# A change to a kernel

A Trainium2 kernel in raw Bass. Each change is traced through the code before it is run; then its result is given, and at the end why.

## The inputs

From the reference program:

~~~python
D_MODEL = 1024
BATCH = 1
SEQ = 256
DEPTH = 2
DEC_BATCH = 8
DEC_SEQ = 1
PAST_LEN = 256
PAGE_SIZE = 128
N_A_LAYERS = DEPTH // 2
N_B_LAYERS = DEPTH - N_A_LAYERS
N_DENSE = (DEPTH + 1) // 2
N_MOE = DEPTH // 2
GLA_HEADS = 4
GLA_KEY_DIM = D_MODEL // 2
GLA_VAL_DIM = D_MODEL
GLA_DK = GLA_KEY_DIM // GLA_HEADS
GLA_DV = GLA_VAL_DIM // GLA_HEADS
GLA_GATE_RANK = 16
GLA_GATE_NORM = 16.0
GLA_CHUNK = 64
GLA_IN_DIM = 2 * GLA_KEY_DIM + 2 * GLA_VAL_DIM + GLA_GATE_RANK
SB_HEADS = 16
SB_HEAD_DIM = D_MODEL // SB_HEADS
SB_QBLOCK = 128
SB_BIAS_INIT = -7.0
D_FF = 2816
N_EXPERTS = 8
TOP_K = 2
D_FF_EXPERT = 3584
EPS = 1e-6
kernel_name = "yoco_gla_stickbreaking_adaln_decoder_step"
~~~

The reference program's inputs, by name, type and shape:

~~~text
x_prompt: float32 [1, 256, 1024]
x_sample: float32 [8, 1, 1024]
cache_k: float32 [20, 128, 16, 64]
cache_v: float32 [20, 128, 16, 64]
state_gla: float32 [1, 8, 4, 128, 256]
page_table: int32 [8, 2]
c_prompt: float32 [1, 1024]
c_sample: float32 [8, 1024]
ada_w: float32 [2, 1024, 6144]
ada_b: float32 [2, 6144]
norm_mix: float32 [2, 1024]
norm_ffn: float32 [2, 1024]
gla_w_in: float32 [1, 1024, 3088]
gla_w_gate2: float32 [1, 16, 512]
gla_b_gate: float32 [1, 512]
gla_norm: float32 [1, 256]
gla_w_out: float32 [1, 1024, 1024]
kv_norm: float32 [1024]
kv_ada_w: float32 [1024, 2048]
kv_ada_b: float32 [2048]
kv_w: float32 [1024, 2048]
sb_w_q: float32 [1, 1024, 1024]
sb_b: float32 [1, 16]
sb_w_out: float32 [1, 1024, 1024]
ffn_w_gate_up: float32 [1, 1024, 5632]
ffn_w_down: float32 [1, 2816, 1024]
moe_w_router: float32 [1, 1024, 8]
moe_b_router: float32 [1, 8]
moe_w_gate_up: float32 [1, 8, 1024, 7168]
moe_w_down: float32 [1, 8, 3584, 1024]
final_norm: float32 [1024]
final_ada_w: float32 [1024, 2048]
final_ada_b: float32 [2048]
~~~

## The kernel

This version passes the check below. Parts that the changes do not touch are left out, as marked.

~~~python
from contextlib import ExitStack
import concourse.bass as bass
from concourse import mybir
ALU = mybir.AluOpType
ACT = mybir.ActivationFunctionType
AX = mybir.AxisListType
F32 = mybir.dt.float32
F32R = mybir.dt.float32r
U32 = mybir.dt.uint32
I32 = mybir.dt.int32
P = 128
D = 1024
KC = D // P
# ... lines 14 to 27 left out
FF, FE, NE = 2816, 3584, 8
# ... lines 29 to 39 left out
CAP = 96
ROUNDS = 3
OUT = D // (ROUNDS + 1)
ROUNDS_AT = (3, 3, 2, 3, 3, 3, 3, 2)
CAP_AT = [STRIP * r for r in ROUNDS_AT]
LIGHT = [p for p in range(len(ROUNDS_AT)) if ROUNDS_AT[p] == 2]
# ... lines 46 to 62 left out
FIRST_OF = [PART_OF.index(part) for part in PART_OF]
# ... lines 64 to 83 left out
    SLOT_AT.append(SLOT_AT[TILE_AT[STAYS[tile]]] if tile in STAYS else (SLOT_AT[-1] + 1) % RING if SLOT_AT else 0)
    BEFORE.append(max((n for n, s in enumerate(SLOT_AT[:-1]) if s == SLOT_AT[-1]), default=None))
BASE = SLOT_AT[-1] + 1
OLD_SLOTS = [(BASE + j) % RING for j in range(RING)]
LAST_IN = [max(n for n, s in enumerate(SLOT_AT) if s == slot) for slot in OLD_SLOTS]
HALVES = ((0, 512), (2048, 384))
HALF_TILES = 4
UP_TILES = 4 * HALF_TILES
DOWN_CHUNKS = (4, 4, 4, 4, 3, 3, 3, 3)
PER_E = UP_TILES + len(DOWN_CHUNKS)
EARLY_TILE = ("ada", 30)
# ... lines 95 to 101 stand in the diff
SPLIT = [t for t in STREAM if t[0] not in ("k_cache", "v_cache", "ada")]
UNIT_AT = {t: 4 * n for n, t in enumerate(SPLIT)}
LATE = [UNIT_AT[kind, 0] + m for kind in ("gla_in", "gla_out", "sb_out") for m in range(AHEAD)]
NU = 4 * len(SPLIT)
BLOCKS = ([("gla_in", i) for i in range(24)] + [("gla_out", i) for i in range(8)] + [("ffn_up", i) for i in range(44)]
          + [("ffn_down", i) for i in range(8)] + [("sb_q", i) for i in range(8)] + [("kv", i) for i in range(16)]
          + [("sb_out", i) for i in range(8)])
BLOCK_AT = {k: n for n, k in enumerate(BLOCKS)}
BY_ACT = ("gla_in", "kv", "sb_q")
NEVER = -1.0e30
ELSEWHERE = 1000.0
# ... lines 113 to 122 left out
def build(nc, A, O, cap=CAP):
    y_prompt, y_sample, k_prompt, v_prompt, gla_prompt, k_sample, v_sample, gla_sample = O
    ctx = ExitStack()
    with ctx:
# ... lines 127 to 156 left out
        before = sb("before", [P, P])
# ... lines 158 to 166 left out
        psum = ctx.enter_context(nc.psum_tensor("psum", [P, 8 * 512], F32))
        pb = [psum[:, i * 512:(i + 1) * 512] for i in range(8)]
        stages = ctx.enter_context(ExitStack())
        def st_sb(stage, name, shape, dt=F32):
            return stage.enter_context(nc.sbuf_tensor(name, shape, dt))
# ... lines 172 to 281 left out
        place = st_sb(over_h_tok, "place", [CAP, 2, TP])
        over_h_tok.close()
        h_tok = st_sb(stage, "h_tok", [P, TT, D])
        place_s = st_sb(stage, "place_s", [CAP, NE, NB])
        slot_m = st_sb(stage, "slot_m", [P, NE, TT])
        slot_no = st_sb(stage, "slot_no", [P, CAP])
        token_r = st_sb(stage, "token_r", [P, TT, 2], F32R)
        row_from = st_sb(stage, "row_from", [P, NE], U32)
        x_tok = st_sb(stage, "x_tok", [P, 2, D])
        e_ring += [st_sb(stage, "e_ring2", [P, TILE])] + [ring[slot] for slot in OLD_SLOTS]
        gathered = ExitStack()
        routing = ExitStack()
        picks = st_sb(routing, "picks", [P, NE * TT, CAP], F32R)
        routing.close()
        row_bc = st_sb(gathered, "row_bc", [P, 3, D])
        xe_rows = st_sb(gathered, "xe_rows", [CAP, D])
        xe = st_sb(gathered, "xe", [P, KC, CAP])
        at = st_sb(gathered, "at", [P, FEC, CAP])
        silu_e = st_sb(gathered, "silu_e", [P, ROUNDS * 512])
# ... lines 301 to 307 stand in the diff
        gathered.close()
# ... lines 309 to 315 stand in the diff
        gated = st_sb(stage, "gated", [P, 2, T])
        act_m = st_sb(stage, "act_m", [P, FEC, T])
        ytok = st_sb(stage, "ytok", [P, TT, D])
        stage.close()
        def sel(b):
            return ident[0:NB, b:b + 1].to_broadcast([NB, P])
        S = {}
        def named(*names):
            for n in names:
                S[n] = sem(n)
        named("consts", "c_zero", "small_loaded", "c_loaded", "x_loaded", "vec_turned", "vec_kept",
# ... lines 327 to 329 left out
              "hh_ready", "hsh_ready", "hsl_ready", "hl_ready", "kept_act", "kept_dve", "silu_done", "act_step", "dve_step",
              "r_done", "r_kept", "out_gates", "gate_done", "log_sig", "args_ready", "exps_ready", "decayed",
              "scores_done", "scores_kept",
              "v_turned", "v_kept", "o_done", "o_scaled", "o_root", "o_rstd", "u_done", "state_ready", "kvs_turned", "kvs_kept", "k_rows_ready",
              "q_pad_ready", "outer_done", "o_turned", "o_gated", "o_hi", "os_scaled", "os_turned",
              "s_updated", *(f"s0_moved{b}" for b in range(NB)),
              "os_done", "state_stored", "act_ready", "act_hi_ready", "kv_turned",
              "kv_kept", "kv_stored", "qs_turned", "qs_kept", "q_stored", *(f"q_row{i}_loaded" for i in range(Q_ROWS)),
              "att_consts", "bias_ready", "z_s_ready",
              "prod0_ready", "prod1_ready", "z_done", "soft_ready",
              "l_ready", "rc_done", "p_exp", "pv_done", "abs_s", "soft_s", "l_s", "rcs_done", "args_s",
# ... lines 341 to 347 stand in the diff
              "pair_done", "pair_silu", "pair_kept", "gated_ready", "down_done", "down_kept", "experts_done",
              "y_turned", "y_kept", "y_stored")
        for general, sparse in (("gateT_done", "once_turned"),
                             ("gateT_kept", "once_kept"),
                             ("gbc_done", "last_gains"),
                             ("gate_half_done", "y_g_kept"),
                             ("pair_done", "x_final"),
                             ("pair_silu", "root_final"),
                             ("pair_kept", "y_final"),
                             ("gated_ready", "back_turned"),
                             ("down_done", "ss_s"),
# ... lines 359 to 365 left out
        for early, late in (("c_loaded", "e_ring0_loaded"), ("x_loaded", "e_ring1_loaded"), ("vec_turned", "e_ring2_loaded")):
            S[late] = S[early]
# ... lines 368 to 388 left out
        def unit(v, kind, n, ks=4):
            k, c = {"ffn_down": (ks, P)}.get(kind, (KC, P))
# ... lines 391 to 412 left out
        def expert_cols(j, k, lo, n):
            width = 4 * HALVES[j // (2 * HALF_TILES)][1] if j < UP_TILES else D
            return e_ring[j % E_RING][:, k * width + lo:k * width + lo + n]
# ... lines 416 to 429 left out
        def _(eng):
# ... lines 431 to 433 left out
            def load(j, expert):
                i = j % PER_E
                if i < UP_TILES:
                    lo, width = HALVES[i // (2 * HALF_TILES)]
# ... lines 438 to 440 left out
                    src = up[expert, k * P:(k + n) * P, c:c + 4 * width]
                else:
                    n = DOWN_CHUNKS[i - UP_TILES]
                    lo = sum(DOWN_CHUNKS[:i - UP_TILES]) * P
                    width = OUT
                    src = down[expert, lo:lo + n * P, :]
                return (e_ring[j % E_RING][:, 0:n * 4 * width].rearrange("p (k c) -> p k c", k=n),
# ... lines 448 to 512 left out
        def _(eng):
# ... lines 514 to 595 left out
            for t, outs in ((0, (k_prompt, v_prompt)), (1, (k_prompt, v_prompt)), (2, (k_sample, v_sample))):
                for s, o in enumerate(outs):
# ... lines 598 to 626 left out
        def _(eng):
# ... lines 628 to 650 left out
            def ada_strips(i, half):
                whole = len(ADA_PARTS[PART_OF[i]]) > 1
                for g in range(STRIPS):
                    at = half * STRIPS + g
                    k = 2 * (i - FIRST_OF[i]) + half if whole else at
                    last = eng.matmul(part_bank(i)[g * STRIP:(g + 1) * STRIP, :], c_pad[:, k, :],
                                      cols8(slot("ada", i))[:, at, :], start=half == 0 and i == FIRST_OF[i],
                                      stop=half == 1 and i == LAST_OF[i], skip_group_check=True)
# ... lines 659 to 726 left out
            def project(kind, n_tiles, m, first=0, then=None):
                for i in range(first, n_tiles):
                    for js in ((0, 1, 2), (3,)) if i == 0 and m in (IN_FFN, IN_Q) else ((0,), (1,), (2,), (3,)):
# ... lines 730 to 732 left out
                        for k in range(KC):
                            if i == 0 and 0 in js:
                                if k == 0 and m in SHORT_IN:
                                    eng.wait_ge(S["hsl_ready"], SHORT_IN.index(m) + 1)
# ... lines 737 to 831 left out
            def outputs_s(b):
# ... lines 833 to 836 left out
                for g in range(GH):
                    last = eng.matmul(pb[4][g * STRIP:(g + 1) * STRIP, 0:DV], q_pad[:, g, b * STRIP:(b + 1) * STRIP],
                                      s0[b][:, g, :], start=b == 0, stop=b == NB - 1, skip_group_check=True)
# ... lines 840 to 848 left out
            project("gla_in", 6, IN_GLA, first=1, then=lambda i: i in AFTER_IN and AFTER_IN[i][0](*AFTER_IN[i][1:]))
# ... lines 850 to 881 left out
            for i in range(11):
# ... lines 883 to 885 left out
                project("ffn_up", i + 1, IN_FFN, first=i, then=behind_up)
# ... lines 887 to 925 left out
            def z_products(g):
# ... lines 927 to 930 left out
                for a in range(2):
                    eng.matmul(to[a][:, 0:384], sixty_fourth[:], bias_r[:, 2 * g + a:2 * g + a + 1].to_broadcast([P, 384]),
                               start=True, stop=False, skip_group_check=True)
                for a in range(2):
                    eng.matmul(to[a][:, 0:256].rearrange("p (s t) -> p s t", s=2), ident_r[:],
                               never[:].unsqueeze(1).to_broadcast([P, 2, P]), start=False, stop=False, skip_group_check=True)
                for n, (s, t) in enumerate(((0, 0), (1, 1), (0, 1))):
                    for a in range(2):
                        last = eng.matmul(to[a][:, n * P:(n + 1) * P], kvq[heads[a], g, s * P:(s + 1) * P],
                                          kvq[heads[a], 16 + g, t * P:(t + 1) * P], start=False, stop=True,
                                          skip_group_check=True)
                last.then_inc(S["z_done"], 1)
            def later_sums(g):
                eng.wait_ge(S["l_ready"], g + 1)
                lg = l_buf[:, g % 2, :, :]
                for a in range(2):
                    eng.matmul(pb[2 * (g % 2) + a][:, 0:384], neg_after[:], lg[:, a, :], start=False, stop=False,
                               skip_group_check=True)
                for a in range(2):
                    last = eng.matmul(pb[2 * (g % 2) + a][:, 256:384], neg_ones[:], lg[:, a, P:2 * P], start=False, stop=True,
                                      skip_group_check=True)
                last.then_inc(S["rc_done"], 1)
            def values(g):
# ... lines 954 to 958 left out
                for n, (s, t) in enumerate(((0, 0), (0, 1), (1, 1))):
                    for a in range(2):
                        last = eng.matmul(to[a][:, t * P:(t + 1) * P], kvtok[:, s, v[a]], pg[:, a, (0, 2, 1)[n] * P:((0, 2, 1)[n] + 1) * P],
                                          start=s == 0, stop=s == t, skip_group_check=True)
                last.then_inc(S["pv_done"], 1)
            def values_s(i):
# ... lines 965 to 969 left out
                for page in range(PAGES):
                    for g in range(STRIPS):
                        a, odd = g % 2, g // 2
                        lo = (odd * 2 + page) * D + a * 512
                        last = eng.matmul(pb[5][g * STRIP:(g + 1) * STRIP, :], zs[:, page, 2 * i + odd, :], vt[:, lo:lo + 512],
                                          start=page == 0, stop=page == PAGES - 1, skip_group_check=True)
                        if page == PAGES - 1:
                            last.then_inc(S["opv_done"], 1)
            def own_rows(i, done):
                eng.wait_ge(S["own_ready"], i + 1)
                eng.wait_ge(S["hl_ready"], IN_SB_OUT * KC + done)
                for j in range(4):
                    last = eng.matmul(rows_s.rearrange("p (a j) b -> p a j b", a=2)[:, :, j, 2 * i:2 * i + 2],
                                      own_v.rearrange("p h d -> p (h d)")[:, j * P:(j + 1) * P],
                                      sel_own.rearrange("p (a o) -> p a o", a=2), start=True, stop=True, skip_group_check=True)
# ... lines 985 to 993 left out
            for g in range(G + 1):
# ... lines 995 to 1007 left out
                if g == 1:
                    eng.wait_ge(S["l_s"], 1)
                    neg = pb[5][:, 0:P].rearrange("p (b h) -> p b h", b=NB), pb[5][:, P:2 * P].rearrange("p (b h) -> p b h", b=NB)
                    eng.matmul(neg[0], neg_after[:], ls[:, 0, :, :], start=True, stop=False, skip_group_check=True)
                    eng.matmul(neg[0], neg_ones[:], ls[:, 1, :, :], start=False, stop=True, skip_group_check=True)
                    eng.matmul(neg[1], neg_after[:], ls[:, 1, :, :], start=True, stop=True, skip_group_check=True).then_inc(S["rcs_done"], 1)
# ... lines 1014 to 1055 left out
            def find(e, bank):
                for t in range(TT):
                    last = eng.matmul(bank[0:CAP, 2 * e:2 * e + 2], picks[0:TOK[t], e * TT + t, :], token_r[0:TOK[t], t, :],
# ... lines 1059 to 1069 left out
            ada_turn(31)
            eng.wait_ge(S["most_ready"], 1)
            busiest = eng.value_load(most[0:1, 0:1], min_val=0, max_val=T)
            with eng.If(busiest <= cap):
                eng.wait_ge(S["last_gains"], 1)
                for n, row in enumerate((mod[:, GATE[FFN1]:GATE[FFN1] + KC, 0], gain[:, FINAL, :, 0],
                                         mod[:, SHIFT[FINAL]:SHIFT[FINAL] + KC, 0])):
                    last = eng.transpose(pb[2][0:KC, n * P:(n + 1) * P], row, ident[:])
                last.then_inc(S["once_turned"], 1)
                def turn_rows(bank0, n):
                    for a in range(2):
                        for k in range(4):
# ... lines 1082 to 1090 stand in the diff
                                              skip_group_check=True)
                    return last
                def rounds(outs, tokens, j, k, width, first, stop, opens):
                    for r in range(ROUNDS):
                        start = first and r in opens
                        w, rest = expert_cols(j, k, r * width, width), expert_cols(j, k, ROUNDS * width, width)
                        for g in range(ROUNDS):
                            strip = slice(g * STRIP, (g + 1) * STRIP)
                            eng.matmul(outs[r][strip, :], tokens[:, strip], w, start=start, stop=stop, skip_group_check=True)
                        last = eng.matmul(outs[r][CAP:P, :], tokens[:, r * STRIP:(r + 1) * STRIP], rest, start=start, stop=stop,
                                          skip_group_check=True)
                    return last
                def light_rounds(outs, tokens, j, k, width, first, stop):
                    for r in range(2):
                        for s in range(4):
                            w = expert_cols(j, k, (2 * r + s // 2) * width, width)
                            last = eng.matmul(outs[r][s * STRIP:(s + 1) * STRIP, :], tokens[:, s % 2 * STRIP:(s % 2 + 1) * STRIP], w,
                                              start=first and r == 0, stop=stop, skip_group_check=True)
                    return last
                def down_outs(e):
                    return [psum[:, Y_BANKS[e] * 512 + r * OUT:Y_BANKS[e] * 512 + (r + 1) * OUT] for r in range(ROUNDS_AT[e])]
# ... lines 1112 to 1120 left out
                def find_weights():
                    eng.wait_ge(S["gates_kept"], 1)
                    for e in range(NE):
                        for t in range(TT):
                            n = TOK[t]
                            last = eng.matmul(pb[5][0:CAP, e:e + 1], picks[0:n, e * TT + t, :].bitcast(F32), gate_tok[0:n, t, e:e + 1],
                                              start=t == 0, stop=t == TT - 1)
                    last.then_inc(S["weights_found"], 1)
                def spread_row(n):
                    if n == 0:
                        eng.wait_ge(S["weights_kept"], 1)
                    else:
                        eng.wait_ge(S["row_kept"], n)
                    for k in range(KC):
# ... lines 1135 to 1156 stand in the diff
                    eng.wait_ge(S["y_e_kept"], NE + 1)
                    for k in range(KC):
                        last = eng.matmul(pb[3][:, k * NB:(k + 1) * NB], y_e[0:n, k * P:(k + 1) * P], place_s[0:n, NE - 1, :],
                                          start=True, stop=True)
# ... lines 1161 to 1167 stand in the diff
                                          y_g[0:n, c * 512:(c + 1) * 512], start=True, stop=True)
                    last.then_inc(S["back_turned"], 1)
                turn_x()
                eng.wait_ge(S["expert_rows"], 16)
                turn_rows(6, CAP_AT[0])
                eng.wait_ge(S["once_kept"], 5)
                for e in range(NE):
                    eng.wait_ge(S["xe_act_kept"], e + 1)
                    eng.wait_ge(S["xe_dve_kept"], e + 1)
# ... lines 1177 to 1182 stand in the diff
                                eng.wait_ge(S["gate_up_kept"], 2 * e + half)
                            if tile == 0 and s == 1 and e + half == 0:
                                eng.wait_ge(S["rows_placed"], 6)
                            expert_landed(eng, e, j)
                            width = HALVES[half][1]
# ... lines 1188 to 1202 stand in the diff
                                if e in LIGHT:
                                    last = light_rounds(down_outs(e), at[:, c, :], j, k, OUT, c == 0, c == FEC - 1)
# ... lines 1205 to 1210 stand in the diff
                        if e == LIGHT[0] and j == WEIGHTS_AT:
# ... lines 1212 to 1221 stand in the diff
                eng.wait_ge(S["ss_s"], 1)
                eng.matmul(pb[4][:, 0:NB], ones[:], squares_s[:], start=True, stop=True).then_inc(S["sum_s"], 1)
                eng.wait_ge(S["hs_final"], 1)
                for k in range(KC):
                    last = eng.transpose(pb[5 + k // 4][0:NB, k % 4 * P:(k % 4 + 1) * P], h[:, k, TP:T], ident[:])
                last.then_inc(S["hs_turned"], 1)
            with eng.Else():
                eng.wait_ge(S["expert_rows"], 16)
                eng.wait_ge(S["down_kept"], 1)
                for t in range(TT):
                    n = TOK[t]
# ... lines 1233 to 1281 left out
        def _(eng):
# ... lines 1283 to 1287 left out
            def split(m, late=False):
# ... lines 1289 to 1296 left out
                if kind == "gla_out" and i == 0 and m % UNITS in S_UNITS:
                    eng.wait_ge(S[f"s0_moved{S0 + 2 * S_UNITS.index(m % UNITS)}"], 32)
# ... lines 1299 to 1315 left out
            def first_splits(kind, first=0):
                for m in range(first, AHEAD):
# ... lines 1318 to 1392 left out
            def split_during(kind, n_tiles, first=0):
                for u in range(4 * first, 4 * n_tiles):
# ... lines 1395 to 1571 left out
            with eng.If(busiest <= cap):
                def keep_rows(e, bank=3):
                    n = CAP_AT[e]
                    eng.wait_ge(S["xe_turned"], 2 * e + 1)
                    eng.copy(xe[:, 0:4, 0:n], pb[bank][:, 0:4 * CAP].rearrange("p (k c) -> p k c", k=4)[:, :, 0:n]).then_inc(S["xe_act_kept"], 1)
# ... lines 1577 to 1581 left out
                keep_rows(0, 6)
                def keep_row(n):
                    eng.wait_ge(S["row_spread"], n + 1)
                    eng.copy(row_bc[:, n, :].rearrange("p (b c) -> p b c", b=2), bank_pair(0)).then_inc(S["row_kept"], 1)
                def one_expert(e):
                    n = ROUNDS_AT[e]
                    for half in range(2):
                        width = HALVES[half][1]
                        if e == LIGHT[0] and half == 1:
                            for row in range(3):
                                keep_row(row)
                        eng.wait_ge(S["tile_used"], e * PER_E + (half * 2 + 1) * HALF_TILES)
                        if half == 1:
                            eng.wait_ge(S["gate_up_kept"], e * 2 + 1)
                        eng.activation(silu_e[:, 0:n * width].rearrange("p (r c) -> p r c", r=n),
                                       psum[:, 0:n * 512].rearrange("p (r c) -> p r c", r=n)[:, :, 0:width],
                                       ACT.Silu).then_inc(S["e_silu"], 1)
                def keep_last_columns(y):
                    for r in range(ROUNDS):
                        eng.copy(y[r * STRIP:(r + 1) * STRIP, ROUNDS * OUT:D], psum[CAP:P, 6 * 512 + r * OUT:6 * 512 + (r + 1) * OUT])
                def keep_first_columns(y):
                    eng.copy(y[0:CAP, 0:ROUNDS * OUT], psum[0:CAP, 6 * 512:6 * 512 + ROUNDS * OUT]).then_inc(S["y_e_kept"], 1)
                def keep_pieces(y, bank, odd):
                    n = 2 * STRIP
                    return eng.copy(y[0:n, :].rearrange("p (r s c) -> p r s c", r=2, s=2)[:, :, odd, :],
                                    pb[bank][odd * n:odd * n + n, :].rearrange("p (r c) -> p r c", r=2))
                eng.wait_ge(S["h_rows_sent"], 16 * TT)
                for e in range(NE - 1):
                    one_expert(e)
                    keep_rows(e + 1)
                    eng.wait_ge(S["tile_used"], e * PER_E + PER_E)
                    if e in LIGHT:
                        keep_pieces(y_of[e], Y_BANKS[e], 1)
                        keep_pieces(y_of[e], Y_BANKS[e], 0).then_inc(S["y_e_kept"], 1)
                    else:
                        keep_last_columns(y_of[e])
# ... lines 1618 to 1630 stand in the diff
                def put_out(t):
                    eng.wait_ge(S["y_final"], t + 1)
                    eng.dma_start(y_prompt[0, t * P:(t + 1) * P, :], x_tok[:, t, :]).then_inc(S["y_stored"], 16)
                root_of(0)
                root_of(1)
                put_out(0)
                eng.wait_ge(S["sum_s"], 1)
                eng.activation(squares_s[:], pb[4][:, 0:NB], ACT.Sqrt, bias=tiny[:], scale=1.0 / D).then_inc(S["root_s"], 1)
                put_out(1)
                eng.wait_ge(S["hs_turned"], 1)
                link(eng.copy(y_e[0:NB, :], psum[0:NB, 5 * 512:7 * 512]))
                eng.dma_start(y_sample.rearrange("b s d -> (b s) d"), y_e[0:NB, :]).then_inc(S["y_stored"], 16)
# ... lines 1643 to 1661 left out
        def _(eng):
# ... lines 1663 to 1667 left out
            def split(m, late=False):
# ... lines 1669 to 1673 left out
                if kind == "gla_out" and i == 0 and m % UNITS in S_UNITS:
                    eng.wait_ge(S[f"s0_moved{S0 + 2 * S_UNITS.index(m % UNITS) + 1}"], 32)
                eng.tensor_tensor(unit(w_lo, kind, m, ks), quarter(slot(kind, i), kind, m % 4, ks),
                                  unit(w_hi, kind, m, ks), ALU.subtract).then_inc(S["lo_ready"], 1)
            def first_splits(kind, first=0):
                for m in range(first, AHEAD):
# ... lines 1680 to 1754 left out
            eng.wait_ge(S["hsh_ready"], SHORT.index(MIX0) + 1)
# ... lines 1756 to 1765 left out
            def norm(m):
# ... lines 1767 to 1780 left out
                if m in SHORT:
                    for k in range(KC + 1):
                        if k < KC:
                            scale_short(m, k)
                        if k == 0:
                            eng.wait_ge(S["hsh_ready"], SHORT.index(m) + 1)
# ... lines 1787 to 1796 left out
            def split_during(kind, n_tiles, first=0):
                for u in range(4 * first, 4 * n_tiles):
# ... lines 1799 to 1963 left out
            for half in range(2):
                split_during("ffn_down", DOWN_ROWS * half + DOWN_ROWS - 1, first=DOWN_ROWS * half)
# ... lines 1966 to 1983 left out
            eng.wait_ge(S["hsh_ready"], SHORT.index(KV) + 1)
# ... lines 1985 to 2060 left out
            eng.tensor_scalar(slot_no[:], iota[:, 0:CAP], -ELSEWHERE, None, ALU.add)
# ... lines 2062 to 2064 left out
            for at_place, rank in ((0, -1), (1, 2), (LIGHT[0], 0), (LIGHT[1], 1)):
# ... lines 2066 to 2095 left out
            def pick_rows(lo, hi):
                n = (hi - lo) * TT
                return eng.tensor_tensor(picks[:, lo * TT:hi * TT, :], slot_no[:].unsqueeze(1).to_broadcast([P, n, CAP]),
                                         slot_m[:, lo:hi, :].rearrange("p e t -> p (e t)").unsqueeze(2).to_broadcast([P, n, CAP]),
# ... lines 2100 to 2107 left out
            link(eng.tensor_scalar(load_of[:, 1:NE], size_rank[:, 1:NE], float(len(LIGHT)), float(STRIP), ALU.is_lt, ALU.mult))
# ... lines 2109 to 2112 left out
            eng.tensor_copy(row_from[0:CAP, 0:1], pb[4][0:CAP, 0:1]).then_inc(S["rows_placed"], 1)
# ... lines 2114 to 2129 left out
            with eng.If(busiest <= cap):
# ... lines 2131 to 2136 left out
                found = pb[3][0:CAP, 2:2 * NE].rearrange("p (e n) -> p e n", n=2)[:, :, 0]
                by_place = by_pair[0:CAP, 1:NE, 1:NE]
                link(eng.tensor_tensor(by_place, is_at[0:CAP, 1:NE, 1:NE], found.unsqueeze(1).to_broadcast([CAP, NE - 1, NE - 1]),
                                       ALU.mult))
                link(eng.tensor_reduce(size_key[0:CAP, 1:NE], by_place, AX.X, ALU.add))
                eng.tensor_copy(row_from[0:CAP, 1:NE], size_key[0:CAP, 1:NE]).then_inc(S["rows_placed"], 2)
                eng.tensor_tensor(gate_tok[:], hit[:], per_expert(w1[:, 0:TT]), ALU.mult)
                link(eng.tensor_tensor(by_second[:], hit2[:], per_expert(w2[:, 0:TT]), ALU.mult))
                eng.tensor_tensor(gate_tok[:], gate_tok[:], by_second[:], ALU.add).then_inc(S["gates_kept"], 1)
                def keep_rows(e, bank=4):
                    n = CAP_AT[e]
                    eng.wait_ge(S["xe_turned"], 2 * e + 2)
                    eng.tensor_copy(xe[:, 4:KC, 0:n],
                                    pb[bank][:, 0:4 * CAP].rearrange("p (k c) -> p k c", k=4)[:, :, 0:n]).then_inc(S["xe_dve_kept"], 1)
                def gate_rows():
                    n = 2 * STRIP
                    pieces = lambda v, odd: v.rearrange("p (r s c) -> p r s c", r=2, s=2)[:, :, odd, :]
                    eng.tensor_tensor(pieces(y_g[0:n, :], 0), pb[Y_BANKS[-1]][0:n, :].rearrange("p (r c) -> p r c", r=2),
                                      pieces(row_bc[0:n, 0, :], 0), ALU.mult).then_inc(S["y_g_kept"], 1)
                    eng.wait_ge(S["y_e_kept"], NE)
                    eng.tensor_tensor(pieces(y_g[0:n, :], 1), pieces(y_e[0:n, :], 1), pieces(row_bc[0:n, 0, :], 1),
                                      ALU.mult).then_inc(S["y_g_kept"], 1)
                keep_rows(0, 7)
                eng.wait_ge(S["h_rows_sent"], 16 * TT)
                def keep_weights():
                    link(eng.tensor_copy(row_no[0:CAP, 0, :], row_from[0:CAP, :]))
                    for t in (1, 2):
                        eng.tensor_scalar(row_no[0:CAP, t, :], row_no[0:CAP, 0, :], float(-t * P), None, ALU.add)
                    eng.wait_ge(S["weights_found"], 1)
                    link(eng.tensor_tensor(by_pair[0:CAP, :, :], is_at[0:CAP, :, :],
                                           pb[5][0:CAP, 0:NE].unsqueeze(1).to_broadcast([CAP, NE, NE]), ALU.mult))
                    link(eng.tensor_reduce(weight_at[0:CAP, :], by_pair[0:CAP, :, :], AX.X, ALU.add))
                    eng.nop().then_inc(S["weights_kept"], 1)
                def place_expert(p):
                    n = CAP_AT[p]
                    if p >= 2:
                        eng.wait_ge(S["placed"], p - 1)
                    for t in range(TT):
                        to = place_s[0:n, p, :] if t == 2 else place[0:n, p % 2, t * P:(t + 1) * P]
# ... lines 2176 to 2184 stand in the diff
                def one_expert(e, in_front=((), ())):
                    rounds = ROUNDS_AT[e]
                    for half in range(2):
                        for also in in_front[half]:
                            also()
                        width = HALVES[half][1]
                        by_round = lambda v: v[:, 0:rounds * width].rearrange("p (r c) -> p r c", r=rounds)
                        eng.wait_ge(S["tile_used"], e * PER_E + (half + 1) * 2 * HALF_TILES)
                        eng.wait_ge(S["e_silu"], e * 2 + (half + 1))
                        if half == 1:
                            eng.wait_ge(S["at_kept"], e * 2 + 1)
                        eng.tensor_tensor(by_round(act_e), by_round(silu_e),
                                          psum[:, rounds * 512:2 * rounds * 512].rearrange("p (r c) -> p r c", r=rounds)[:, :, 0:width],
                                          ALU.mult).then_inc(S["gate_up_kept"], 1)
                        eng.wait_ge(S["gate_up_kept"], e * 2 + (half + 1))
                        lo, n = HALVES[half][0] // P, width // STRIP
                        for r in range(rounds):
# ... lines 2202 to 2234 stand in the diff
                    link(eng.reciprocal(square_sum[:, t:t + 1], square_sum[:, t:t + 1]))
                    eng.scalar_tensor_tensor(x_tok[:, t, :], scaled_x[:, t, :], square_sum[:, t:t + 1], row_bc[:, 2, :],
                                             ALU.mult, ALU.add).then_inc(S["y_final"], 1)
# ... lines 2238 to 2244 stand in the diff
                finish(0)
                scale(1)
                finish(1)
                eng.wait_ge(S["root_s"], 1)
                link(eng.reciprocal(squares_s[:], squares_s[:]))
                link(eng.tensor_tensor(hs, xs, squares_s[:].unsqueeze(1).to_broadcast([P, KC, NB]), ALU.mult))
                link(eng.tensor_tensor(hs, hs, gain[:, FINAL, :, 1:NC9], ALU.mult))
                eng.tensor_tensor(hs, hs, mod[:, SHIFT[FINAL]:SHIFT[FINAL] + KC, 1:NC9], ALU.add).then_inc(S["hs_final"], 1)
            with eng.Else():
                steps[0] = branched
                eng.tensor_tensor(gate_tok[:], hit[:], per_expert(w1[:, 0:TT]), ALU.mult)
# ... lines 2256 to 2264 left out
                with eng.Fori(0, NE) as it:
                    for n in range(FEC):
                        if n in (0, 16):
                            eng.wait_ge(S["pair_silu"], it * FEC + (16 if n == 0 else FEC))
                            eng.nop().then_inc(S["tile_used"], HALF_TILES)
# ... lines 2270 to 2276 left out
                        if n in (15, FEC - 1):
                            eng.nop().then_inc(S["tile_used"], HALF_TILES)
                    for n in range(64):
# ... lines 2280 to 2282 left out
                        if n % 8 == 7:
                            eng.nop().then_inc(S["tile_used"], 1)
                eng.wait_ge(S["down_kept"], NE * 64 + 1)
                eng.nop().then_inc(S["experts_done"], 1)
                norm(FINAL)
_OUTS = [(1, TP, D), (NB, 1, D), (1, TP, SH, SD), (1, TP, SH, SD), (1, 1, GH, DK, DV), (NB, 1, SH, SD), (NB, 1, SH, SD),
         (1, NB, GH, DK, DV)]
def kernel(**inputs):
# ... lines 2291 to 2300 left out
    outs = [nc.dram_tensor(f"out_{i}", s, F32, kind="ExternalOutput").ap() for i, s in enumerate(_OUTS)]
    build(nc, ins, outs)
    r = _run(nc, [arrays], core_ids=[0])
    return tuple(r.results[0][f"out_{i}"] for i in range(len(_OUTS)))
~~~

## The check

Each version is built for the chip and then run in the instruction-level simulator with its race detector on. The run must end, and the outputs must be finite and agree with the reference within bounds. A version can fail by a data race, a semaphore race, a deadlock, NaN or inf, wrong values, a read of memory that it has not written, or a refusal by the build. The simulator fills memory that was never written with NaN and refuses most reads of bytes that still belong to an earlier tile.

## Change 1, to the kernel above

~~~diff
--- before.py
+++ after.py
@@ -95,7 +95,8 @@
 ROWS_TURN_AT = 21
 WEIGHTS_AT = 4
 SPREAD_AT = (6, 8, 10)
-PLACE_AT = (4, 6, 8, 10, 12, 14, 16)
+PLACED_IN = {LIGHT[0]: range(LIGHT[0]), LIGHT[1]: range(LIGHT[0], len(ROUNDS_AT) - 1)}
+PLACE_AT = {0: 12, 1: 14, 2: 5, 3: 7, 4: 9, 5: 11, 6: 13}
 SAMPLES_AT = 18
 WORK = 13 * 1024 + 96
 WORK3 = WORK - 3 * P - SH
@@ -301,7 +302,7 @@
         act_e = st_sb(gathered, "act_e", [P, ROUNDS * 512])
         y_e = st_sb(gathered, "y_e", [P, D])
         y_g = st_sb(gathered, "y_g", [P, D])
-        y_more = st_sb(gathered, "y_more", [CAP, D])
+        y_more = st_sb(gathered, "y_more", [P, D])
         gate_s = st_sb(gathered, "gate_s", [NB, 2, NB])
         square_sum = st_sb(gathered, "square_sum", [P, 2])
         squares_s = st_sb(gathered, "squares_s", [P, NB])
@@ -309,7 +310,7 @@
         last_kept = y_g[0:KC, 0:3 * P]
         over_h = h[:].rearrange("p k t -> p (k t)")
         y_of = [over_h[:, 0:D], over_h[:, D:2 * D], scaled_x[:, 0, :], scaled_x[:, 1, :], y_g[:], y_e[:], y_more[:], y_e[:]]
-        Y_BANKS = [6] * (NE - 1) + [1]
+        Y_BANKS = [1 if p in LIGHT else 6 for p in range(NE)]
         TOKEN_BANKS = ((4, 5), (6, 7))
         gate_bc = st_sb(stage, "gate_bc", [P, NE, T])
         gateT = st_sb(stage, "gateT", [NE, T])
@@ -341,7 +342,7 @@
               "exps_s", "opv_done", "own_ready", "os_done_all", "os_hi", "os_lo", "logits_done",
               "order_ready", "gates_exp", "gates_exp_done", "gates_ready", "count_done", "most_ready", "h_tok_turned", "h_tok_kept",
               "lg_kept", "lg_turned", "rows_found", "rows_placed", "h_rows_sent", "expert_rows",
-              "gates_kept", "weights_found", "weights_kept", "row_spread", "row_kept", "place_ready", "placed",
+              "gates_kept", "weights_found", "weights_kept", "row_spread", "row_kept", "place_ready", "placed", "samples_added",
               "tile_used", "xe_turned", "xe_act_kept", "xe_dve_kept", "gate_up_kept", "e_silu",
               "y_e_kept",
               "down_part", "gateT_done", "gateT_kept", "gbc_done", "gbc_kept", "gate_half_done",
@@ -1082,9 +1083,11 @@
                             last = eng.transpose(pb[bank0 + a][:, k * CAP:k * CAP + n], xe_rows[0:n, (4 * a + k) * P:(4 * a + k + 1) * P],
                                                  ident[0:n, 0:n])
                         last.then_inc(S["xe_turned"], 1)
-                def up_rounds(outs, tokens, j, k, width, first, stop):
+                def up_rounds(outs, tokens, j, k, width, first, stop, behind=None):
                     pieces = expert_cols(j, k, 0, 4 * width).rearrange("p (c s i) -> p c s i", c=4, s=4)
-                    for r in range(len(outs)):
+                    for r in ((0, 2, 1) if behind else range(len(outs))):
+                        if behind and r == 1:
+                            eng.wait_ge(S["y_e_kept"], behind)
                         for s in range(4):
                             last = eng.matmul(outs[r][s * STRIP:(s + 1) * STRIP, :].rearrange("p (c i) -> p c i", c=4),
                                               tokens[:, r * STRIP:(r + 1) * STRIP], pieces[:, :, s, :], start=first, stop=stop,
@@ -1135,22 +1138,24 @@
                         last = eng.matmul(pb[TOKEN_BANKS[0][k // 4]][:, k % 4 * P:(k % 4 + 1) * P], ident[0:KC, k:k + 1].to_broadcast([KC, P]),
                                           last_kept[:, n * P:(n + 1) * P], start=True, stop=True)
                     last.then_inc(S["row_spread"], 1)
-                def place_tokens(p):
+                def place_tokens(e, p):
                     n = CAP_AT[p]
-                    if p == 0:
-                        eng.wait_ge(S["y_e_kept"], NE - 1)
+                    if p == PLACED_IN[e][0]:
+                        eng.wait_ge(S["y_e_kept"], e)
+                        eng.wait_ge(S["row_kept"], 3)
                     eng.wait_ge(S["place_ready"], p + 1)
                     for t in range(2):
                         for c in range(2):
                             last = eng.matmul(pb[TOKEN_BANKS[t][c]], place[0:n, p % 2, t * P:(t + 1) * P],
-                                              y_of[p][0:n, c * 512:(c + 1) * 512], start=p == 0, stop=p == NE - 2)
+                                              y_of[p][0:n, c * 512:(c + 1) * 512], start=p == PLACED_IN[e][0], stop=p == PLACED_IN[e][-1])
                     last.then_inc(S["placed"], 1)
-                def place_samples():
-                    for p in range(NE - 1):
+                def place_samples(e):
+                    for p in PLACED_IN[e]:
                         n = CAP_AT[p]
                         for k in range(KC):
                             last = eng.matmul(pb[0][:, k * NB:(k + 1) * NB], y_of[p][0:n, k * P:(k + 1) * P], place_s[0:n, p, :],
-                                              start=p == 0 and k == 0, stop=p == NE - 2, skip_group_check=True)
+                                              start=p == PLACED_IN[e][0] and k == 0, stop=p == PLACED_IN[e][-1],
+                                              skip_group_check=True)
                     last.then_inc(S["back_turned"], 1)
                 def last_samples():
                     n = CAP_AT[-1]
@@ -1161,7 +1166,7 @@
                     last.then_inc(S["back_turned"], 1)
                 def last_tokens(t):
                     n = CAP_AT[-1]
-                    eng.wait_ge(S["x_final"], t + 1)
+                    eng.wait_ge(S["x_final"], 3 + t)
                     eng.wait_ge(S["y_g_kept"], 2)
                     for c in range(2):
                         last = eng.matmul(pb[TOKEN_BANKS[t][c]], place[0:n, (NE - 1) % 2, t * P:(t + 1) * P],
@@ -1177,6 +1182,8 @@
                     for j in range(PER_E):
                         if j < UP_TILES:
                             half, s, tile = j // (2 * HALF_TILES), j % (2 * HALF_TILES) // HALF_TILES, j % HALF_TILES
+                            if j == 0 and e == LIGHT[0] + 1:
+                                eng.wait_ge(S["samples_added"], 1)
                             if tile == 0 and s == 0 and e + half >= 1:
                                 eng.wait_ge(S["e_silu"], 2 * e + half)
                             if tile == 0 and s == 1 and e + half >= 1:
@@ -1188,15 +1195,16 @@
                             outs = [pb[ROUNDS_AT[e] * s + r][:, 0:width] for r in range(ROUNDS_AT[e])]
                             for n in range(2):
                                 k = 2 * tile + n
-                                last = up_rounds(outs, xe[:, k, :], j, n, width, k == 0, k == KC - 1)
+                                last = up_rounds(outs, xe[:, k, :], j, n, width, k == 0, k == KC - 1,
+                                                 behind=e if j == 0 and n == 0 and e == LIGHT[0] + 1 else None)
                         else:
                             i = j - UP_TILES
                             if i in (0, 4):
                                 eng.wait_ge(S["at_kept"], 2 * e + 1 + i // 4)
                             if i == 0 and e >= 1:
                                 eng.wait_ge(S["y_e_kept"], e)
-                            if i == 0 and e == NE - 1:
-                                eng.wait_ge(S["e_silu"], 2 * NE)
+                            if i == 0 and e in LIGHT:
+                                eng.wait_ge(S["e_silu"], 2 * e + 2)
                             expert_landed(eng, e, j)
                             for k in range(DOWN_CHUNKS[i]):
                                 c = sum(DOWN_CHUNKS[:i]) + k
@@ -1205,6 +1213,8 @@
                                 else:
                                     last = rounds(down_outs(e), at[:, c, :], j, k, OUT, c == 0, c == FEC - 1, opens=(0, 2))
                         last.then_inc(S["tile_used"], 1)
+                        if j == ROWS_TURN_AT and e == LIGHT[0]:
+                            eng.wait_ge(S["x_final"], 2)
                         if j == ROWS_TURN_AT and e + 1 < NE:
                             eng.wait_ge(S["expert_rows"], 16 * (e + 2))
                             turn_rows(3, CAP_AT[e + 1])
@@ -1212,10 +1222,11 @@
                             find_weights()
                         if e == LIGHT[0] and j in SPREAD_AT:
                             spread_row(SPREAD_AT.index(j))
-                        if e == NE - 1 and j in PLACE_AT:
-                            place_tokens(PLACE_AT.index(j))
-                        if e == NE - 1 and j == SAMPLES_AT:
-                            place_samples()
+                        for p in PLACED_IN.get(e, ()):
+                            if j == PLACE_AT[p]:
+                                place_tokens(e, p)
+                        if e in LIGHT and j == SAMPLES_AT:
+                            place_samples(e)
                 last_tokens(0)
                 last_tokens(1)
                 last_samples()
@@ -1618,13 +1629,13 @@
                         keep_first_columns(y_of[e])
                 one_expert(NE - 1)
                 eng.preload_act_table_set("sqrt_and_others")
-                eng.wait_ge(S["back_turned"], 1)
+                eng.wait_ge(S["back_turned"], 2)
                 eng.wait_ge(S["tile_used"], NE * PER_E)
                 keep_pieces(y_e, Y_BANKS[-1], 1).then_inc(S["y_e_kept"], 1)
                 eng.wait_ge(S["y_g_kept"], 1)
                 keep_pieces(y_e, Y_BANKS[-1], 0).then_inc(S["y_e_kept"], 1)
                 def root_of(t):
-                    eng.wait_ge(S["x_final"], 3 + t)
+                    eng.wait_ge(S["x_final"], 5 + t)
                     link(eng.activation(ring[0][:, t * D:(t + 1) * D], x_tok[:, t, :], ACT.Square, accum_out=square_sum[:, t:t + 1]))
                     eng.activation(square_sum[:, t:t + 1], square_sum[:, t:t + 1], ACT.Sqrt, bias=tiny[:],
                                    scale=1.0 / D).then_inc(S["root_final"], 1)
@@ -2176,9 +2187,9 @@
                         last = eng.tensor_scalar(to, iota[0:n, 0:TOK[t]], row_no[0:n, t, p:p + 1], weight_at[0:n, p:p + 1],
                                                  ALU.is_equal, ALU.mult)
                     last.then_inc(S["place_ready"], 1)
-                def early(t):
-                    sums = (act_e, silu_e)[t][:, 0:D]
-                    eng.wait_ge(S["placed"], NE - 1)
+                def early(e, t):
+                    sums = ((act_e, silu_e) if e == NE - 1 else (y_g, y_more))[t][:, 0:D]
+                    eng.wait_ge(S["placed"], PLACED_IN[e][-1] + 1)
                     link(eng.tensor_tensor(sums.rearrange("p (b c) -> p b c", b=2), bank_pair(t),
                                            row_bc[:, 0, :].rearrange("p (b c) -> p b c", b=2), ALU.mult))
                     eng.tensor_tensor(x_tok[:, t, :], x_tok[:, t, :], sums, ALU.add).then_inc(S["x_final"], 1)
@@ -2202,33 +2213,39 @@
                             turned = eng.transpose(at[:, lo:lo + n, r * STRIP:(r + 1) * STRIP].rearrange("p (c k) t -> p c k t", c=4),
                                                    act_e[:, r * width:(r + 1) * width].rearrange("p (c i k) -> p c k i", c=4, i=STRIP))
                         turned.then_inc(S["at_kept"], 1)
-                for e in range(NE - 1):
-                    one_expert(e, ((keep_weights,), ()) if e == LIGHT[0] else ((), ()))
-                    keep_rows(e + 1)
                 xs, hs = x[:, :, TP:T], h[:, :, TP:T]
                 def add_samples(bank):
                     got = pb[bank][:, 0:KC * NB].rearrange("p (k b) -> p k b", b=NB)
                     link(eng.tensor_tensor(tmp8[:], got, mod[:, GATE[FFN1]:GATE[FFN1] + KC, 1:NC9], ALU.mult))
                     link(eng.tensor_tensor(xs, xs, tmp8[:], ALU.add))
-                place_expert(0)
-                place_expert(1)
-                one_expert(NE - 1, ((lambda: place_expert(2), lambda: place_expert(3)),
-                                    (lambda: place_expert(4), lambda: place_expert(5), lambda: place_expert(6))))
+                def add_early(e):
+                    early(e, 0)
+                    early(e, 1)
+                    eng.wait_ge(S["back_turned"], 1 + LIGHT.index(e))
+                    add_samples(0)
+                    eng.nop().then_inc(S["samples_added"], 1)
+                for e in range(NE - 1):
+                    if e == LIGHT[0]:
+                        one_expert(e, ((keep_weights,), (lambda: place_expert(0), lambda: place_expert(1))))
+                        eng.wait_ge(S["row_kept"], 3)
+                        add_early(e)
+                    else:
+                        one_expert(e)
+                    keep_rows(e + 1)
+                place_expert(2)
+                place_expert(3)
+                one_expert(NE - 1, ((lambda: place_expert(4),), (lambda: place_expert(5), lambda: place_expert(6))))
                 eng.wait_ge(S["at_kept"], 2 * NE)
-                eng.wait_ge(S["row_kept"], 3)
                 place_expert(NE - 1)
-                early(0)
-                early(1)
-                eng.wait_ge(S["back_turned"], 1)
-                add_samples(0)
+                add_early(NE - 1)
                 eng.wait_ge(S["tile_used"], NE * PER_E)
                 gate_rows()
                 def add_last(t):
-                    eng.wait_ge(S["back_turned"], 2 + t)
+                    eng.wait_ge(S["back_turned"], 3 + t)
                     two = lambda v: v.rearrange("p (b c) -> p b c", b=2)
                     eng.tensor_tensor(two(x_tok[:, t, :]), bank_pair(t), two(x_tok[:, t, :]), ALU.add).then_inc(S["x_final"], 1)
                 def scale(t):
-                    eng.wait_ge(S["x_final"], 3 + t)
+                    eng.wait_ge(S["x_final"], 5 + t)
                     eng.tensor_tensor(scaled_x[:, t, :], x_tok[:, t, :], row_bc[:, 1, :], ALU.mult)
                 def finish(t):
                     eng.wait_ge(S["root_final"], t + 1)
@@ -2238,7 +2255,7 @@
                 add_last(0)
                 scale(0)
                 add_last(1)
-                eng.wait_ge(S["back_turned"], 4)
+                eng.wait_ge(S["back_turned"], 5)
                 add_samples(3)
                 link(eng.tensor_tensor(tmp8[:], xs, xs, ALU.mult))
                 eng.tensor_reduce(squares_s[:], tmp8[:].rearrange("p k b -> p b k"), AX.X, ALU.add).then_inc(S["ss_s"], 1)
~~~

### Trace

1. Hunks in order.
 - `PLACED_IN = {2: range(2), 7: range(2, 7)}` (`LIGHT` is [2, 7]); `PLACE_AT` is now keyed by place.
 - `y_more` goes from CAP to P partitions.
 - `Y_BANKS` is 1 for places 2 and 7, else 6.
 - New semaphore `samples_added`.
 - `up_rounds` gets `behind`, order 0, 2, 1.
 - `place_tokens`, `place_samples` run in two groups (banks 4 to 7, and bank 0).
 - `last_tokens` waits `x_final` 3 + t.
 - PE waits: `samples_added` at e=3 j=0, `e_silu` for both light experts, `x_final` 2 at j=21 of e=2.
 - ACT: `back_turned` 2, `root_of` on 5 + t.
 - DVE: `early(e, t)` with scratch `y_g`/`y_more` for e=2; `add_early`; `place_expert` calls moved; `back_turned` 3 + t and 5.

2. Space. `y_more` keeps D fp32 columns, and a tile with fewer partitions already reserves its bytes on all 128. No byte is added per partition. `samples_added` is one more semaphore; the Trainium skill gives 256 per core. The full list is partly left out, so that count cannot be formed.

3. Expert 2's down output in bank 1. Its up tiles use `pb[2*s + r]`: banks 0, 1 for s=0 and 2, 3 for s=1. ACT's Silu of half 1 reads banks 0, 1. Can the first down matmul (j=16) overtake it? `if i == 0 and e in LIGHT: eng.wait_ge(S["e_silu"], 2 * e + 2)` waits for 6, the count after that Silu. Closed. `light_rounds` starts only on r=0; r=1 uses the other 256 columns, whose bits that start cleared, so it overwrites and then accumulates.

4. Expert 3's first tile writes banks 0, 1, 2. Bank 1 still holds expert 2's output. `behind=e` is 3 at j=0, n=0, so r=1 comes last, after `y_e_kept` >= 3, which ACT's second `keep_pieces(y_of[2], 1)` raises. ACT gets there after `tile_used` 72, already raised at expert 2's end. The n=1 call has no `behind` but follows the same wait. Bank 2 was read by DVE's half-1 product; PE's wait for `at_kept` 6 at j=20 of e=2 lies after that product. Bank 0 is covered by `samples_added` >= 1.

5. First placing group. At e=2, `find_weights` runs at j=4 and spread rows at 6, 8, 10 in banks 4, 5. `place_tokens(2, 0)` at j=12 waits `y_e_kept` 2 (expert 1's banks 6, 7 emptied), `row_kept` 3 (banks 4, 5 emptied) and `place_ready` 1. Is that a cycle? ACT keeps the rows after the half-0 Silu and before its wait on `tile_used` 60, so it needs only PE's j=10. DVE runs `keep_weights`, half 0 (needs `tile_used` 56 and `e_silu` 5), then `place_expert(0)` and `(1)`, which wait on no `placed`. PE at j=12 needs `gate_up_kept` 5, from half 0. No cycle; j=14 takes `place_ready` 2 likewise.

6. Is the `place` buffer free that early? It shares space with `h_tok`, whose sends DVE awaits with `h_rows_sent` 16*TT before any expert. `row_no` and `weight_at` come from `keep_weights`, linked, in front of half 0. `picks`, 9216 bytes, lies under `row_bc` at 12288 bytes, not under `y_g` or `y_more`, so `early(2)` cannot clobber it.

7. Samples of group one. `place_samples(2)` at j=18 writes bank 0, read last by the Silu awaited at j=16. It starts with p=0, k=0 alone; that clears the bank's bits, so other columns first overwrite and p=1 adds. `y_of[0]`, `y_of[1]` and both `place_s` parts are covered by the earlier waits. `back_turned` becomes 1.

8. DVE's `add_early(2)`: `row_kept` 3, then `placed` 2. Scratch `y_g` holds `last_kept`, which PE read in the spread rows; `row_kept` and `placed` follow these reads. `y_more` has no contents yet and is fully written, 128 partitions, before use; the shape change serves that. The sum step is linked before its read. ACT rewrites `y_g` at e=4 and `y_more` at e=6, behind `tile_used` raised after PE's `x_final` 2 wait, so the reads are ordered.

9. Bank 4 at j=21 of e=2: `turn_rows(3, ...)` writes banks 3 and 4, while `early(2, 0)` reads 4, 5. The new `x_final` 2 wait stands before it and also covers 6, 7. DVE reaches that count from `placed` 2 without needing j=21. DVE may still read bank 0 then, while PE writes 3 and 4: different banks. DVE's `keep_rows(3)` follows `add_early`, and the transposes are not held up by it. The trailing `nop` increment follows a `link`ed add; a nop alone is no completion signal per the Trainium skill, so this leans on `link`'s wait. Its body is left out, but bank 0's read is the first linked op and its result feeds the second. PE's e=3 also waits `xe_dve_kept` 4, which DVE raises later in its queue.

10. Second group. `place_expert(2)`, `(3)` need `placed` 1 and 2, both done in e=2. At e=7: j=5 takes `place_ready` 3 and `y_e_kept` 7; j=7 takes 4. `place_expert(4)` waits `placed` 3, raised after j=5, before DVE asks for `tile_used` 176 (j=7). j=9 takes `place_ready` 5, already given. `place_expert(5)` needs `placed` 4 (j=7), `(6)` needs 5 (j=9); j=11 and j=13 take 6 and 7. PE's `gate_up_kept` 15 at j=12 comes from half 0. `place_expert(7)` waits 6, so place 5 has released buffer 1. No deadlock.

11. Banks in e=7: placing from j=5 in 4 to 7. Bank 4's turned rows were kept before e=7 (`xe_dve_kept` 8); 6 and 7 by `y_e_kept` 7. Group start is p=2 and stop p=6, matching `range(2, 7)`; place 2 has 64 rows on both operands.

12. Counters. `x_final`: 1, 2 from e=2, 3, 4 from e=7, 5, 6 from `add_last`. `last_tokens` on 3 + t is the read of its banks; `root_of` and `scale` on 5 + t fit. `back_turned`: 1, 2, then 3, 4, 5; `add_last` on 3 + t and samples on 5 fit. ACT's `back_turned` 2 protects `y_e` as `y_of[5]`; `gate_rows` overwrites `y_g` after the same count on DVE.

13. Arithmetic: x gains gate times places 0 and 1, then gate times 2 to 6, then the gated last expert. The sum is the same. `x_tok` is read again by DVE in `early(7)`, ordered through PE's `x_final` 2 and DVE's later waits on PE.

14. No fault follows from the printed lines. The riskiest access is expert 3's write of bank 1 under expert 2's unkept output, closed by `eng.wait_ge(S["y_e_kept"], behind)`; next is bank 4 at j=21, closed by `x_final` 2. The semaphore total remains the one unformed count. The forecast is a pass.

Verdict before the run: it passes the check (chance of passing: 84 in 100).

### Result

The version passed the check. It also gave the right result on a Trainium2 chip.

## Why change 1 passed

A near version failed with a data race:

~~~text
PsumBankConflict: PSUM bank conflict (core 0): PE WRITE(psum) and the earlier Activation READ(psum) both use PSUM bank 4, partitions 0-31, and nothing orders them: the earlier instruction is Activation instruction #467 and engine PE is only synchronized with Activation instructions through #466.
Prior Instruction I-14403 : ACT TensorCopy wait:S[row_spread]>=3 out=[dt.float32@row_bc_set+2048:[[3072, 128], [1, 1024]]] in=[dt.float32@psum_set+2048:[[4096, 128], [1, 1024]]]  update:S[row_kept]++1
[cut]
~~~

From that version to this one:

~~~diff
--- before.py
+++ after.py
@@ -1084,7 +1084,9 @@
                                                  ident[0:n, 0:n])
                         last.then_inc(S["xe_turned"], 1)
-                def up_rounds(outs, tokens, j, k, width, first, stop):
+                def up_rounds(outs, tokens, j, k, width, first, stop, behind=None):
                     pieces = expert_cols(j, k, 0, 4 * width).rearrange("p (c s i) -> p c s i", c=4, s=4)
-                    for r in range(len(outs)):
+                    for r in ((0, 2, 1) if behind else range(len(outs))):
+                        if behind and r == 1:
+                            eng.wait_ge(S["y_e_kept"], behind)
                         for s in range(4):
                             last = eng.matmul(outs[r][s * STRIP:(s + 1) * STRIP, :].rearrange("p (c i) -> p c i", c=4),
@@ -1141,4 +1143,5 @@
                     if p == PLACED_IN[e][0]:
                         eng.wait_ge(S["y_e_kept"], e)
+                        eng.wait_ge(S["row_kept"], 3)
                     eng.wait_ge(S["place_ready"], p + 1)
                     for t in range(2):
@@ -1193,5 +1196,6 @@
                             for n in range(2):
                                 k = 2 * tile + n
-                                last = up_rounds(outs, xe[:, k, :], j, n, width, k == 0, k == KC - 1)
+                                last = up_rounds(outs, xe[:, k, :], j, n, width, k == 0, k == KC - 1,
+                                                 behind=e if j == 0 and n == 0 and e == LIGHT[0] + 1 else None)
                         else:
                             i = j - UP_TILES
~~~

The place that could most easily have broken is PE's first placing matmul after expert 2's j=12, which starts bank 4. ACT's `keep_row(2)` reads banks 4 and 5 through `bank_pair(0)`, after the spread row at j=10. In `place_tokens`, `eng.wait_ge(S["row_kept"], 3)` holds PE until that copy is complete.

The near version lacks this line. It also lacks the `behind` wait for bank 1, but the message is about bank 4, which that wait does not concern. Its message names ACT #467: it waits `row_spread` >= 3, reads `psum_set+2048` (4 * 512, bank 4), writes `row_bc_set+2048` (row 2) and raises `row_kept`. It is the third copy. PE knew ACT only through #466, which fits `spread_row(2)` waiting for `row_kept` 2. The PE write is not printed as an instruction; likely it is `place_tokens(2, 0)`. `y_e_kept` 2 is older than the copy, and `place_ready` 1 comes from DVE, which awaits no `row_kept` before it.

Before the change, placing began in the last expert behind `y_e_kept` 7, raised later on ACT's queue than the three copies.

The rule, from the message and the Trainium skill: two engines on one PSUM bank and quadrant need an ordering between them.

The trace in hindsight. Step 5 decided it: it names `row_kept` 3 as what empties banks 4 and 5, and shows that ACT reaches the third copy before its wait on `tile_used` 60, so the wait makes no cycle. That is the pair in the near version's message. Step 14 ranks bank 1 and bank 4 at j=21 as the riskiest, while the run that failed met bank 4 likely at j=12, which step 5 had closed. Step 9 rests on `link`, whose body is left out, and step 2 leaves the semaphore total unformed; the build and the check settle both for this version. The reported chip run separately shows the right result there.

To carry over. When matmuls that reuse PSUM banks are moved earlier, check that PE waits for the completion count of the last evacuating copy of each bank or for a later count that covers that copy, not for an older count or a signal from an engine that never waited for that copy.
